# A change to a kernel

A Trainium2 kernel in Tile. Each change is traced through the code before it is run; then its result is given, and at the end why.

## The inputs

From the reference program:

~~~python
D_MODEL = 1024
BATCH = 1
SEQ = 512
DEPTH = 2
GRID_W = 64
D_GROUP = 256
N_GROUPS = 4
D_MIX = N_GROUPS * D_GROUP
HEAD_DIM = 64
CONV_A_WIDTH = 31
CONV_B_WIDTH = 3
SWA_Q_HEADS = D_GROUP // HEAD_DIM
SWA_KV_HEADS = 2
SWA_WINDOW = 128
SWA_BLOCK = 128
NA_HEADS = D_GROUP // HEAD_DIM
NA_KH_MAX = 8
NA_KW = 16
ROPE_THETA = 10000.0
EPS = 1e-6
NEG_INF = -1e30
SPLIT_SIZES = (
    D_GROUP, D_GROUP, D_GROUP,
    D_GROUP, D_GROUP, D_GROUP, D_GROUP,
    SWA_Q_HEADS * HEAD_DIM, SWA_KV_HEADS * HEAD_DIM,
    SWA_KV_HEADS * HEAD_DIM, D_GROUP,
    NA_HEADS * HEAD_DIM, NA_HEADS * HEAD_DIM,
    NA_HEADS * HEAD_DIM, D_GROUP,
)
D_IN = sum(SPLIT_SIZES)
POOL_GROUPS = 4
POOL_GROUP_DIM = D_MODEL // 16
POOL_WIDTH = POOL_GROUPS * POOL_GROUP_DIM
POOL_WINDOWS = (2, 4, 8, 16)
MLA_HEADS = 8
MLA_NOPE_DIM = D_MODEL // 16
MLA_ROPE_DIM = D_MODEL // 32
MLA_V_DIM = D_MODEL // 16
MLA_Q_RANK = 3 * D_MODEL // 8
MLA_KV_RANK = D_MODEL // 4
Q_BLOCK = 128
LRU_HEADS = 4
def setup_inputs(seed=0):
    out = dict(first_inputs(seed))
    for name, value in second_inputs(seed + 1).items():
        if name != "x":
            out[name + "_2"] = value
    return out
def setup_inputs(seed=0):
    import zlib
    import numpy as np
    out = dict(_drawn_inputs(seed))
    spreads = {}
    factors = {'conv_a_b': 4.096,
     'ln_a_g': 3.239,
     'ln_a_b': 8.0,
     'swa_sink': 8.0,
     'na_rpb': 8.0,
     'g_q_2': 8.0,
     'g_kv_2': 6.788,
     'b_lru_a_2': 48.336,
     'b_lru_x_2': 23.309,
     'b_gate_2': 8.0}
    for name, (base, spread) in spreads.items():
        noise = np.random.default_rng([zlib.crc32(name.encode()), seed]).standard_normal(out[name].shape)
        drawn = base * np.exp(spread * noise) if base else spread * noise
        out[name] = __import__('jax').numpy.asarray(drawn.astype(out[name].dtype))
    for name, factor in factors.items():
        out[name] = (out[name] * factor).astype(out[name].dtype)
    return out
~~~

## The kernel

This version passes the check below. Parts that the changes do not touch are left out, as marked.

~~~python
from contextlib import ExitStack
import numpy as np
import concourse.bass as bass
import concourse.tile as tile
from concourse import mybir
from concourse._compat import with_exitstack
F32 = mybir.dt.float32
F32R = mybir.dt.float32r
I32 = mybir.dt.int32
AF = mybir.ActivationFunctionType
ALU = mybir.AluOpType
AX = mybir.AxisListType
PSUM = bass.MemoryType.PSUM
P = 128
S = 512
D = 1024
KD = D // P
DEPTH = 2
EPS = 1e-6
NEG = -1e30
# ... lines 21 to 26 stand in the diff
    ("norm_g", DEPTH, D), ("conv_a_b", DEPTH, 256), ("ln_a_g", DEPTH, 256), ("ln_a_b", DEPTH, 256),
    ("final_norm_g", 1, D), ("g_mix_2", DEPTH, D), ("pool_scale_2", DEPTH, 256), ("g_q_2", DEPTH, 384),
    ("g_kv_2", DEPTH, 256), ("conv_b_2", DEPTH, 256), ("b_lru_a_2", DEPTH, 256), ("b_lru_x_2", DEPTH, 256),
# ... lines 30 to 42 left out
def two_blocks(ctx: ExitStack, tc: tile.TileContext, g: dict):
    nc = tc.nc
    V, A, G, T = nc.vector, nc.scalar, nc.gpsimd, nc.tensor
    cst = ctx.enter_context(tc.tile_pool(name="cst", bufs=1))
    wp = ctx.enter_context(tc.tile_pool(name="wp", bufs=1))
    ap_ = ctx.enter_context(tc.tile_pool(name="act", bufs=1))
    ps = ctx.enter_context(tc.tile_pool(name="ps", bufs=1, space=PSUM))
    cnt = [0]
    def uniq(n):
        cnt[0] += 1
        return f"{n}_{cnt[0]}"
    def work(n="w", shape=(P, S), dt=F32):
        return ap_.tile(list(shape), dt, tag="work", name=uniq(n), bufs=WORK)
    def gate(n="g", shape=(P, S), dt=F32):
        return ap_.tile(list(shape), dt, tag="gate", name=uniq(n), bufs=16)
    def hl(n="hl"):
        return ap_.tile([P, S], F32R, tag="hl", name=uniq(n), bufs=32)
    def small(n="s", dt=F32):
        return ap_.tile([P, 8], dt, tag="small", name=uniq(n), bufs=24)
    def mmps(n="mm"):
        return ps.tile([P, S], F32, tag="mm", name=uniq(n), bufs=3)
    def auxps(n="aux"):
        return ps.tile([P, S], F32, tag="aux", name=uniq(n), bufs=1)
    def scps(n="sc"):
        return ps.tile([P, S], F32, tag="sc", name=uniq(n), bufs=2)
    def tps(n="t"):
        return ps.tile([P, S], F32, tag="t", name=uniq(n), bufs=1)
    def ops(n="o"):
        return ps.tile([P, S], F32, tag="o", name=uniq(n), bufs=1)
    x = [ap_.tile([P, S], F32, tag=f"x{k}", name=f"x{k}", bufs=1) for k in range(KD)]
    vec = cst.tile([P, NVEC], F32, name="vec")
# ... lines 74 to 83 left out
    ones = cst.tile([P, P], F32, name="ones")
    G.memset(ones, 1.0)
    mean256 = cst.tile([P, P], F32, name="mean256")
    G.memset(mean256, 1.0 / 256)
    ident_r = cst.tile([P, P], F32R, name="ident_r")
    def split(src, hi, lo, scale=None, n=None):
        if scale is None:
            A.activation(hi, src, AF.Copy)
            V.tensor_tensor(lo, src, hi.bitcast(F32), op=ALU.subtract)
        else:
            A.activation(hi, src, AF.Copy, scale=scale)
            V.scalar_tensor_tensor(lo, src, scale, hi.bitcast(F32), op0=ALU.mult, op1=ALU.subtract)
    def split_tile(src, scale=None, n="h"):
        hi, lo = hl(n + "h"), hl(n + "l")
        split(src, hi, lo, scale)
# ... lines 99 to 108 stand in the diff
        return h, l
    def mm3(out, terms):
        n = len(terms)
        for i, ((wh, wl), (xh, xl)) in enumerate(terms):
            T.matmul(out, lhsT=wh, rhs=xh, start=(i == 0), stop=False)
            T.matmul(out, lhsT=wh, rhs=xl, start=False, stop=False)
            T.matmul(out, lhsT=wl, rhs=xh, start=False, stop=(i == n - 1))
    def gemm(dram, xs, out=None, w=None):
        kk = len(xs)
        h, l = w or weights(dram, kk, P)
        out = mmps() if out is None else out
        mm3(out, [((h[:, k, :], l[:, k, :]), xs[k]) for k in range(kk)])
        return out
    def token_sums(parts):
        p = auxps("ss")
        for i, t in enumerate(parts):
            T.matmul(p, lhsT=ones, rhs=t, start=(i == 0), stop=(i == len(parts) - 1))
# ... lines 126 to 136 left out
        V.tensor_scalar(y.bitcast(I32), v.bitcast(I32), 1, None, op0=ALU.arith_shift_right)
        V.tensor_scalar(y.bitcast(I32), y.bitcast(I32), -1.0, float(0x5F3759DF), op0=ALU.mult, op1=ALU.add)
        for _ in range(3):
# ... lines 140 to 146 left out
        V.tensor_tensor(yl, y, yh.bitcast(F32), op=ALU.subtract)
# ... lines 148 to 157 left out
    class SumSq:
        def __init__(self, eng=G):
            self.acc, self.last, self.eng = None, None, eng
        def add(self, src, scale=1.0):
            sq = work("sq")
            A.activation(sq, src, AF.Square, scale=scale)
            if self.last is not None:
                if self.acc is None:
                    self.acc = self.last
                else:
                    new = work("sqa")
# ... lines 169 to 171 left out
        def parts(self, at_once=False):
            if self.acc is None:
                return [self.last]
            if at_once:
                return [self.acc, self.last]
            new = work("sqa")
            V.tensor_tensor(new, self.acc, self.last, op=ALU.add)
            return [new]
    def transpose_into(out, in_):
        T.matmul(out, lhsT=in_, rhs=ident, is_transpose=True, start=True, stop=True)
    def rope_sums(t, pm, cos, sin):
        rot = auxps("rot")
        T.matmul(rot, lhsT=pm, rhs=t, start=True, stop=True)
        a, b = work("ra"), work("rb")
        V.tensor_tensor(a, t, cos, op=ALU.mult)
        V.tensor_tensor(b, rot, sin, op=ALU.mult)
        return a, b
# ... lines 189 to 237 stand in the diff
        t = work("tz")
        A.activation(t, z, AF.Tanh, scale=0.5)
        zz = work("zz")
        V.scalar_tensor_tensor(zz, t, 1.0, z, op0=ALU.add, op1=ALU.mult)
        return zz
    def scaled(p, R, n="e", alloc=work):
        t = alloc(n)
        V.tensor_tensor(t, p, R, op=ALU.mult)
        return t
    first_w = weights(g["w_in"][0, CQ], KD, P)
    for k in range(1, KD):
# ... lines 249 to 252 left out
    for k in range(KD):
        xs.append(split_tile(x[k], col("norm_g", 0, k), "x"))
        sq.add(x[k])
    hvec = cst.tile([P, NVEC], F32, name="hvec")
    V.tensor_scalar(hvec, vec, 0.5, None, op0=ALU.mult)
# ... lines 258 to 261 left out
    A.activation(ident_r, ident, AF.Copy)
    R = rstd_of(sq.parts(), D)
    pm64 = const("pm64", (P, P))
# ... lines 265 to 270 stand in the diff
    V.tensor_scalar(hvec, vec, 0.5, None, op0=ALU.mult)
    def hcol(name, l, c):
# ... lines 273 to 275 left out
    A.activation(ident_r, ident, AF.Copy)
    R = rstd_of(sq.parts(), D)
    pm64 = const("pm64", (P, P))
    pm32 = const("pm32", (P, P))
    swa_mask = const("swa_mask", (P, 3 * P))
    mla_mask = const("mla_mask", (P, 4 * P))
    sink = cst.tile([P, 2 * 4], F32, name="sink")
# ... lines 283 to 305 stand in the diff
        nc.gpsimd.dma_start(out=cos, in_=g["cos64"])
        nc.gpsimd.dma_start(out=sin, in_=g["sin64"])
        def proj(c):
            return gemm(g["w_in"][l, c], xs)
# ... lines 310 to 337 stand in the diff
                                   op0=ALU.mult, op1=ALU.add)
        for c in range(2):
            v = scaled(proj(AV + c), R, "av")
            t = work("avt")
            A.activation(t, v, AF.Tanh, scale=0.5)
            u = scaled(proj(AU + c), R, "au")
            pad = ap_.tile([P, S + 30], F32, tag="pad", name=uniq("pad"), bufs=3)
            G.memset(pad[:, :15], 0.0)
            G.memset(pad[:, S + 15 :], 0.0)
            V.scalar_tensor_tensor(pad[:, 15 : S + 15], t, 1.0, u, op0=ALU.add, op1=ALU.mult)
            acc = ap_.tile([P, S], F32, tag="hc", name=uniq("hc"), bufs=2)
            V.tensor_scalar(acc, pad[:, 0:S], hcol("conv_a_w", l, c * 31), col("conv_a_b", l, c),
                            op0=ALU.mult, op1=ALU.add)
# ... lines 351 to 411 stand in the diff
                V.scalar_tensor_tensor(acc, pad[:, k : k + S], col("conv_b_w", l, c * 3 + k), acc,
                                       op0=ALU.mult, op1=ALU.add)
            bg = scaled(proj(BB + c), R, "bb")
            V.tensor_tensor(bg, acc, bg, op=ALU.mult)
# ... lines 416 to 437 stand in the diff
            mu = auxps("mu")
            for c in range(2):
                T.matmul(mu, lhsT=mean256, rhs=hc[c], start=(c == 0), stop=(c == 1))
            ssq = SumSq()
            for c in range(2):
                V.tensor_tensor(hc[c], hc[c], mu, op=ALU.subtract)
                ssq.add(hc[c])
            rl = rstd_of(ssq.parts(), 256)
            for c in range(2):
                V.tensor_tensor(hc[c], hc[c], rl, op=ALU.mult)
                t = work("lnt")
                A.activation(t, hc[c], AF.Tanh, bias=hcol("ln_a_b", l, c), scale=hcol("ln_a_g", l, c))
# ... lines 450 to 473 stand in the diff
        nxs = []
        for m in range(KD):
# ... lines 476 to 478 left out
            if last:
                V.tensor_scalar(x[m], x[m], col("final_norm_g", 0, m), None, op0=ALU.mult)
                sqf.add(x[m])
                nxs.append(split_tile(x[m], col("g_mix_2", 0, m), "x"))
            else:
                nxs.append(split_tile(x[m], col("norm_g", l + 1, m), "x"))
        xs = nxs
        v1 = mean_eps(token_sums(sq.parts()), D)
        if not last:
            R = spread(rsqrt(v1))
        else:
            v2 = small("v2")[:, :4]
            V.tensor_scalar(v2, token_sums(sqf.parts()), 1.0 / D, None, op0=ALU.mult)
            V.scalar_tensor_tensor(v2, v1, EPS, v2, op0=ALU.mult, op1=ALU.add)
            R = spread(rsqrt(v2))
            R1 = spread(rsqrt(v1))
            for m in range(KD):
                V.tensor_tensor(x[m], x[m], R1, op=ALU.mult)
    cos = ap_.tile([P, S], F32, tag="cos", name=uniq("cos"), bufs=1)
    sin = ap_.tile([P, S], F32, tag="sin", name=uniq("sin"), bufs=1)
    nc.gpsimd.dma_start(out=cos, in_=g["cos32"])
    nc.gpsimd.dma_start(out=sin, in_=g["sin32"])
    o, w = VCOL["lru_lambda_2"]
    lam = vec[:, o : o + DEPTH * w]
    nl = DEPTH * w
    sp4 = cst.tile([P, nl], F32, name="sp4")
    t0, t1, t2, t3 = (cst.tile([P, nl], F32, name=f"spt{i}") for i in range(4))
    A.activation(t0, lam, AF.Abs)
    A.activation(t0, t0, AF.Exp, scale=-1.0)
    V.tensor_scalar(t1, t0, 2.0, None, op0=ALU.add)
    V.reciprocal(t1, t1)
    V.tensor_tensor(t1, t0, t1, op=ALU.mult)
    V.tensor_tensor(t2, t1, t1, op=ALU.mult)
    V.memset(t3, 1.0 / 19)
    for k in range(17, 0, -2):
        V.tensor_tensor(t3, t3, t2, op=ALU.mult)
        V.tensor_scalar(t3, t3, 1.0 / k, None, op0=ALU.add)
    V.tensor_tensor(t3, t3, t1, op=ALU.mult)
    V.tensor_scalar(t0, lam, -1.0, 0.0, op0=ALU.mult, op1=ALU.max)
    V.scalar_tensor_tensor(sp4, t3, 2.0, t0, op0=ALU.mult, op1=ALU.add)
    V.tensor_scalar(sp4, sp4, 4.0, None, op0=ALU.mult)
    invc = cst.tile([P, 2, 16], F32, name="invc")
    nc.gpsimd.dma_start(out=invc, in_=g["invc"])
    bd = {}
    for l in range(DEPTH):
        for n in ("w_pool_grp_2", "w_lru_a_2", "w_lru_x_2"):
            for c in range(2):
                if l == 0:
                    bd[n, c] = cst.tile([P, P], F32, name=f"bd_{n}_{c}")
                    G.memset(bd[n, c], 0.0)
    for l in range(DEPTH):
        for n in ("w_pool_grp_2", "w_lru_a_2", "w_lru_x_2"):
            for c in range(2):
                for j in range(2):
                    nc.gpsimd.dma_start(out=bd[n, c][64 * j : 64 * j + 64, 64 * j : 64 * j + 64], in_=g[n][l, 2 * c + j])
        def proj(c):
            return gemm(g["w_in_2"][l, c], xs)
        ql, sqq = [], SumSq()
        for c in range(3):
            t = scaled(proj(2 + c), R, "ql")
            sqq.add(t)
            ql.append(split_tile(t, col("g_q_2", l, c), "q"))
        Rq = rstd_of(sqq.parts(), 384)
        kl, sqk = [], SumSq()
        for c in range(2):
            t = scaled(proj(5 + c), R, "kl")
            sqk.add(t)
            kl.append(t)
        Rk = rstd_of(sqk.parts(), 256)
        ckv = []
        for c in range(2):
            t = work("ckv")
            V.tensor_tensor(t, kl[c], Rk, op=ALU.mult)
            ckv.append(split_tile(t, col("g_kv_2", l, c), "c"))
        kr = scaled(proj(7), R, "kr")
        krr = work("krr")
        rope(kr, pm32, cos, sin, krr)
        v = []
        for tt in range(4):
            v.append(ap_.tile([P, S], F32, tag="hc", name=uniq("v"), bufs=2) if tt < 2 else work("v"))
        vh, vl = weights(g["w_v"][l], 2, S)
        for tt in range(4):
            p = mmps("vps")
            mm3(p, [((ckv[k][0][:, tt * P : (tt + 1) * P], ckv[k][1][:, tt * P : (tt + 1) * P]), (vh[:, k, :], vl[:, k, :]))
                    for k in range(2)])
            A.activation(v[tt], p, AF.Copy)
        q, kt, qr = {}, {}, {}
        def qk(c):
            for j in range(2):
                q[2 * c + j], kt[2 * c + j] = gate("q"), gate("k")
            if c % 2 == 0:
                t = scaled(gemm(g["w_q"][l, 4 + c // 2], ql), Rq, "qr")
                qr[c // 2] = rope_sums(t, pm32, cos, sin)
            for j in range(2):
                r0 = 64 * (c % 2) + 32 * j
                V.tensor_tensor(q[2 * c + j][64:96], qr[c // 2][0][r0 : r0 + 32], qr[c // 2][1][r0 : r0 + 32], op=ALU.add)
            p = gemm(g["w_q"][l, c], ql)
            for j in range(2):
                V.tensor_tensor(q[2 * c + j][0:64], p[64 * j : 64 * j + 64], Rq[64 * j : 64 * j + 64], op=ALU.mult)
            p = gemm(g["w_k"][l, c], ckv)
            for j in range(2):
                A.activation(kt[2 * c + j][0:64], p[64 * j : 64 * j + 64], AF.Copy)
                G.tensor_copy(kt[2 * c + j][64:96], krr[64:96])
# ... lines 582 to 591 stand in the diff
        ypool = {}
        def pool(c):
            pu = ap_.tile([P, S + 30], F32, tag="pad", name=uniq("padp"), bufs=3)
            G.memset(pu[:, :16], 0.0)
            V.tensor_tensor(pu[:, 16 : S + 16], proj(c), R, op=ALU.mult)
            cur = pu
            mixed = work("mixed")
            w = 1
            wins = (2, 4) if c == 0 else (8, 16)
            while w < wins[1]:
                nxt = ap_.tile([P, S + 30], F32, tag="pad", name=uniq("padd"), bufs=3)
                G.memset(nxt[:, :16], 0.0)
                V.tensor_tensor(nxt[:, 16 : S + 16], cur[:, 16 : S + 16], cur[:, 16 - w : S + 16 - w], op=ALU.add)
                cur = nxt
                w *= 2
                for j in range(2):
                    if w == wins[j]:
                        r0 = 64 * j
                        V.tensor_tensor(mixed[r0 : r0 + 64, 0:16], cur[r0 : r0 + 64, 16:32], invc[r0 : r0 + 64, c, :],
                                        op=ALU.mult)
                        V.tensor_scalar(mixed[r0 : r0 + 64, 16:], cur[r0 : r0 + 64, 32 : S + 16], 1.0 / w, None,
                                        op0=ALU.mult)
            V.tensor_tensor(mixed, mixed, pu[:, 16 : S + 16], op=ALU.subtract)
            p = auxps("pool")
            T.matmul(p, lhsT=bd["w_pool_grp_2", c], rhs=mixed, start=True, stop=True)
            t = work("yp")
            A.activation(t, p, AF.Copy, scale=col("pool_scale_2", l, c))
            ypool[c] = split_tile(t, None, "yp")
        ylru, lru = {}, {}
        def lru_in(c):
            pu = ap_.tile([P, S + 30], F32, tag="pad", name=uniq("padl"), bufs=3)
            G.memset(pu[:, :3], 0.0)
            V.tensor_tensor(pu[:, 3 : S + 3], proj(8 + c), R, op=ALU.mult)
            u = work("u")
            V.tensor_scalar(u, pu[:, 0:S], col("conv_w_2", l, c * 4), col("conv_b_2", l, c), op0=ALU.mult, op1=ALU.add)
            for k in range(1, 4):
                V.scalar_tensor_tensor(u, pu[:, k : k + S], col("conv_w_2", l, c * 4 + k), u, op0=ALU.mult, op1=ALU.add)
            p = auxps("ga")
            T.matmul(p, lhsT=bd["w_lru_a_2", c], rhs=u, start=True, stop=True)
            tr = work("tr")
            A.activation(tr, p, AF.Tanh, bias=hcol("b_lru_a_2", l, c), scale=0.5)
            p = auxps("gx")
            T.matmul(p, lhsT=bd["w_lru_x_2", c], rhs=u, start=True, stop=True)
            ti = work("ti")
            A.activation(ti, p, AF.Tanh, bias=hcol("b_lru_x_2", l, c), scale=0.5)
            V.scalar_tensor_tensor(ti, ti, 1.0, u, op0=ALU.add, op1=ALU.mult)
            V.tensor_scalar(tr, tr, 1.0, sp4[:, 2 * l + c : 2 * l + c + 1], op0=ALU.add, op1=ALU.mult)
            a = work("a")
            A.activation(a, tr, AF.Exp, scale=-1.0)
            A.activation(tr, tr, AF.Tanh)
            a2 = work("a2")
            A.activation(a2, a, AF.Square)
            V.scalar_tensor_tensor(a2, a2, 1.0, tr, op0=ALU.add, op1=ALU.mult)
            lru[c] = (a, a2, ti)
        def lru_scan():
            for c in range(2):
                a2 = lru[c][1]
                A.activation(a2, a2, AF.Sqrt, scale=0.25)
            for c in range(2):
                a, a2, ti = lru[c]
                V.tensor_tensor(ti, ti, a2, op=ALU.mult)
                V.tensor_tensor_scan(a2, a, ti, 0.0, op0=ALU.mult, op1=ALU.add)
                ylru[c] = split_tile(a2, None, "yl")
        tg1 = {}
        def gate_of(i, m, alloc):
            lg = scaled(proj(10 + 8 * i + m), R, "lg")
            t = alloc("tg")
            A.activation(t, lg, AF.Tanh, bias=hcol("b_gate_2", l, 8 * i + m), scale=0.5)
            return t
        def early_gate(m):
            tg1[m] = gate_of(1, m, gate)
        def heads():
            qk(0)
            yield
            qk(1)
            yield
# ... lines 668 to 678 stand in the diff
            h, lo = weights(g["w_br"][l, m], 8, P)
            acc = None
            for i, k0, ops_ in ((0, 0, ypool), (2, 6, ylru), (1, 2, yo)):
                p = mmps("br")
                mm3(p, [((h[:, k0 + k, :], lo[:, k0 + k, :]), ops_[k]) for k in range(len(ops_))])
                t = work("mgt")
                V.scalar_tensor_tensor(t, tg[i], 1.0, p, op0=ALU.add, op1=ALU.mult)
                if acc is None:
# ... lines 687 to 689 left out
            hi, lo = gate("mh", dt=F32R), gate("ml", dt=F32R)
            split(acc, hi, lo)
            mg.append((hi, lo))
# ... lines 693 to 700 left out
        V.tensor_tensor(rf, rf, rf, op=ALU.mult)
# ... lines 702 to 705 left out
        for qt in range(4):
            f = []
            for c in range(8):
# ... lines 709 to 712 left out
                hi, lo = gate("fh", dt=F32R), gate("fl", dt=F32R)
# ... lines 714 to 727 left out
        R = rstd_of(sq.parts(l == DEPTH - 1), D)
    for m in range(KD):
        ot = work("out")
# ... lines 731 to 770 left out
def _layout(a):
    d = {"xT": a["x"][0].T, "vec": _pack(a)}
    heads = [64 * h + i for h in SWA_ORDER for i in range(64)]
# ... lines 774 to 777 left out
    rows = np.arange(D)
# ... lines 779 to 781 left out
    pad = np.concatenate([a["na_rpb"], np.full((DEPTH, 4, 15, 1), NEG, np.float32)], axis=3)
    qr, qc = np.arange(P)[:, None] // 16, np.arange(P)[:, None] % 16
    rows, cols = [], []
# ... lines 785 to 821 left out
~~~

## The check

Each version is built for the chip and then run in the instruction-level simulator with its race detector on. The run must end, and the outputs must be finite and agree with the reference within bounds. A version can fail by a data race, a semaphore race, a deadlock, NaN or inf, wrong values, a read of memory that it has not written, or a refusal by the build. The simulator fills memory that was never written with NaN and refuses most reads of bytes that still belong to an earlier tile. Tile gives a tile its slot at its first write; tiles of one tag take their slots in the order in which the code first writes them, while other ready work may be reordered; a deadlock over slots is found when the kernel is built.

## Change 1, to the kernel above

~~~diff
--- before.py
+++ after.py
@@ -21,6 +21,8 @@
 FLOOR = -3.0e38
 CH = 1024
 WORK = 9
+PROBS = 2
+RAW, WBUF = 2, 2
 AU, AV, AZ, BB, BC, BX, BZ, CQ, CK, CV, CZ, DQ, DK, DV, DZ = 0, 2, 4, 6, 8, 10, 12, 14, 16, 17, 18, 20, 22, 24, 26
 SWA_ORDER = (0, 2, 1, 3)
 _VECS = [
@@ -99,10 +101,10 @@
         return hi, lo
     def weights(dram, kk, m):
         n = kk * m
-        raw = wp.tile([P, CH], F32, tag="raw", name=uniq("raw"), bufs=2)
+        raw = wp.tile([P, CH], F32, tag="raw", name=uniq("raw"), bufs=RAW)
         nc.sync.dma_start(out=raw[:, :n], in_=dram)
-        hi = wp.tile([P, CH], F32R, tag="whi", name=uniq("whi"), bufs=3)
-        lo = wp.tile([P, CH], F32R, tag="wlo", name=uniq("wlo"), bufs=3)
+        hi = wp.tile([P, CH], F32R, tag="whi", name=uniq("whi"), bufs=WBUF)
+        lo = wp.tile([P, CH], F32R, tag="wlo", name=uniq("wlo"), bufs=WBUF)
         split(raw[:, :n], hi[:, :n], lo[:, :n])
         h = hi[:, :n].rearrange("p (k m) -> p k m", k=kk)
         l = lo[:, :n].rearrange("p (k m) -> p k m", k=kk)
@@ -189,49 +191,78 @@
     def rope(t, pm, cos, sin, out):
         a, b = rope_sums(t, pm, cos, sin)
         V.tensor_tensor(out, a, b, op=ALU.add)
-    def softmax_pv(qs, ks, mask_of, key_blocks, v_of, scale, out, out_rows, nq, sinks=None):
-        for i in range(nq):
-            b0, b1 = key_blocks(i)
+    class Probs:
+        def __init__(self, keys):
+            self.keys = keys
+            self.off = [0]
+            for b0, b1 in keys:
+                self.off.append(self.off[-1] + (b1 - b0) * P)
+        def rows(self, i):
+            return self.p[:, self.off[i] : self.off[i + 1]]
+        def block(self, i, b):
+            o = self.off[i] + (b - self.keys[i][0]) * P
+            return self.p[:, o : o + P]
+        def softmax(self, score, mask_of, scale, sinks=None):
+            self.p = ap_.tile([P, 10 * P], F32, tag="prob", name=uniq("p"), bufs=PROBS)
+            m, sm = small("m")[:, :4], small("sm")[:, :4]
+            for i, (b0, b1) in enumerate(self.keys):
+                sc = scps()
+                n = (b1 - b0) * P
+                score(sc[:, :n], i, b0, b1)
+                V.tensor_tensor_reduce(out=self.rows(i), in0=sc[:, :n], in1=mask_of(i), scale=1.0, scalar=FLOOR,
+                                       op0=ALU.add, op1=ALU.max, accum_out=m[:, i : i + 1])
+                if i == 1:
+                    yield
+            nm = small("nm")[:, :4]
+            if sinks is None:
+                V.tensor_scalar(nm, m, -scale, None, op0=ALU.mult)
+            else:
+                V.tensor_scalar(nm, m, -scale, sinks[1], op0=ALU.mult, op1=ALU.min)
+            yield
+            for i in range(4):
+                A.activation(self.rows(i), self.rows(i), AF.Exp, bias=nm[:, i : i + 1], scale=scale,
+                             accum_out=sm[:, i : i + 1])
+            if sinks is not None:
+                es = small("es")[:, :4]
+                A.activation(es, nm, AF.Exp, bias=sinks[0])
+                V.tensor_tensor(sm, sm, es, op=ALU.add)
+            rs = small("rs")[:, :4]
+            V.reciprocal(rs, sm)
+            for i in range(4):
+                A.activation(self.rows(i), self.rows(i), AF.Copy, scale=rs[:, i : i + 1])
+            yield
+    def pv_blocks(pr, v, out):
+        for i, (b0, b1) in enumerate(pr.keys):
             n = (b1 - b0) * P
-            heads = len(qs)
-            m = small("m")
-            us = []
-            for h in range(heads):
-                sc = scps()
-                T.matmul(sc[:, :n], lhsT=qs[h][:, i * P : (i + 1) * P], rhs=ks[h][:, b0 * P : b1 * P],
-                         start=True, stop=True)
-                u = ap_.tile([P, S], F32, tag="prob", name=uniq("u"), bufs=4)
-                V.tensor_tensor_reduce(out=u[:, :n], in0=sc[:, :n], in1=mask_of(h, i), scale=1.0, scalar=FLOOR,
-                                       op0=ALU.add, op1=ALU.max, accum_out=m[:, h : h + 1])
-                us.append(u)
-            nm = small("nm")
-            if sinks is None:
-                V.tensor_scalar(nm[:, :heads], m[:, :heads], -scale, None, op0=ALU.mult)
+            pt = tps()
+            for b in range(b0, b1):
+                transpose_into(pt[:, (b - b0) * P : (b - b0 + 1) * P], pr.block(i, b))
+            pts = ap_.tile([P, S], F32, tag="pth", name=uniq("pt"), bufs=2)
+            A.activation(pts[:, :n], pt[:, :n], AF.Copy)
+            for b in range(b0, b1):
+                T.matmul(out[:, i * P : (i + 1) * P], lhsT=v(b), rhs=pts[:, (b - b0) * P : (b - b0 + 1) * P],
+                         start=(b == b0), stop=(b == b1 - 1))
+            if i % 2:
+                yield
+    def pv_band(pr, v, out):
+        for n, b in enumerate((1, 3, 2, 0)):
+            q0, q1 = max(b - 1, 0), min(b + 2, 4)
+            w = (q1 - q0) * P
+            pt = tps()
+            for i in range(q0, q1):
+                transpose_into(pt[:, (i - q0) * P : (i - q0 + 1) * P], pr.block(i, b))
+            hi = ap_.tile([P, S], F32R, tag="pth", name=uniq("pth"), bufs=2)
+            lo = ap_.tile([P, S], F32R, tag="ptl", name=uniq("ptl"), bufs=2)
+            split(pt[:, :w], hi[:, :w], lo[:, :w])
+            vv = v(b)
+            if b == 3:
+                T.matmul(out[:, 3 * P :], lhsT=vv, rhs=hi[:, P:w], start=True, stop=False)
+                T.matmul(out[:, 2 * P : 3 * P], lhsT=vv, rhs=hi[:, :P], start=False, stop=False)
             else:
-                V.scalar_tensor_tensor(nm[:, :heads], m[:, :heads], -scale, sinks[1], op0=ALU.mult, op1=ALU.min)
-            sm = small("sm")
-            for h in range(heads):
-                A.activation(us[h][:, :n], us[h][:, :n], AF.Exp, bias=nm[:, h : h + 1], scale=scale,
-                             accum_out=sm[:, h : h + 1])
-            if sinks is not None:
-                es = small("es")
-                V.tensor_tensor(es[:, :heads], nm[:, :heads], sinks[0], op=ALU.add)
-                A.activation(es[:, :heads], es[:, :heads], AF.Exp)
-                V.tensor_tensor(sm[:, :heads], sm[:, :heads], es[:, :heads], op=ALU.add)
-            rs = small("rs")
-            V.reciprocal(rs[:, :heads], sm[:, :heads])
-            for h in range(heads):
-                A.activation(us[h][:, :n], us[h][:, :n], AF.Copy, scale=rs[:, h : h + 1])
-                pt = tps()
-                for b in range(b1 - b0):
-                    transpose_into(pt[:, b * P : (b + 1) * P], us[h][:, b * P : (b + 1) * P])
-                pts = ap_.tile([P, S], F32, tag="probT", name=uniq("pt"), bufs=2)
-                A.activation(pts[:, :n], pt[:, :n], AF.Copy)
-                o = out[h][out_rows[h] : out_rows[h] + 64, i * P : (i + 1) * P]
-                for b in range(b1 - b0):
-                    T.matmul(o, lhsT=v_of(h, b0 + b), rhs=pts[:, b * P : (b + 1) * P],
-                             start=(b == 0), stop=(b == b1 - b0 - 1))
-            yield
+                T.matmul(out[:, q0 * P : q1 * P], lhsT=vv, rhs=hi[:, :w], start=(n == 0), stop=False)
+            T.matmul(out[:64, q0 * P : q1 * P], lhsT=vv[:, :64], rhs=lo[:, :w], start=False, stop=(n == 3))
+            if n % 2:
+                yield
     def gated(z_ps, R):
         z = work("z")
         V.tensor_tensor(z, z_ps, R, op=ALU.mult)
@@ -265,6 +296,8 @@
     swa_mask = const("swa_mask", (P, 3 * P))
     sink = cst.tile([P, 2 * 4], F32, name="sink")
     nc.sync.dma_start(out=sink, in_=g["sink"].to_broadcast([P, 8]))
+    nsink = cst.tile([P, 2 * 4], F32, name="nsink")
+    V.tensor_scalar(nsink, sink, -1.0, None, op0=ALU.mult)
     pm32 = const("pm32", (P, P), nc.gpsimd)
     mla_mask = const("mla_mask", (P, 4 * P), nc.gpsimd)
     hvec = cst.tile([P, NVEC], F32, name="hvec")
@@ -283,23 +316,25 @@
     nc.gpsimd.dma_start(out=sink, in_=g["sink"].to_broadcast([P, 8]))
     nsink = cst.tile([P, 2 * 4], F32, name="nsink")
     V.tensor_scalar(nsink, sink, -1.0, None, op0=ALU.mult)
-    def weave(main, fillers, taps=(), per=0):
-        fillers, taps = iter(fillers), iter(taps)
-        def some():
-            f = next(fillers, None)
-            if f is not None:
-                f()
-            for _ in range(per):
-                t = next(taps, None)
-                if t is not None:
-                    t()
-            return f is not None
-        for _ in main:
-            some()
-        while some():
-            pass
-        for t in taps:
-            t()
+    class Side:
+        def __init__(self, pieces):
+            self.pieces, self.got = dict(pieces), {}
+            self.order = [n for n, _ in pieces]
+        def __getitem__(self, name):
+            if name not in self.got:
+                self.got[name] = self.pieces[name]()
+            return self.got[name]
+        def beside(self, main, steps, taps=(), per=0):
+            taps = iter(taps)
+            done = 0
+            for n, _ in enumerate(main):
+                while done < len(self.order) and done * steps <= n * len(self.order):
+                    self[self.order[done]]
+                    done += 1
+                for _ in range(per):
+                    next(taps, lambda: None)()
+            for name in self.order:
+                self[name]
     for l in range(DEPTH):
         cos = ap_.tile([P, S], F32, tag="cos", name=uniq("cos"), bufs=1)
         sin = ap_.tile([P, S], F32, tag="sin", name=uniq("sin"), bufs=1)
@@ -310,28 +345,67 @@
         y = [None] * 8
         def finish_y(c, src):
             y[c] = split_tile(src, None, "y")
-        def transposed(t, n):
+        def values(t, alloc, n):
             tp = tps()
             for b in range(4):
                 transpose_into(tp[:, b * P : (b + 1) * P], t[:, b * P : (b + 1) * P])
-            v = gate(n)
-            A.activation(v, tp, AF.Copy)
-            return v
+            tp = tp.rearrange("p (b w) -> p b w", b=4)
+            out = []
+            for j in range(2):
+                v = alloc(n)
+                vv = v.rearrange("p (b w) -> p b w", b=4)
+                split(tp[:, :, 64 * j : 64 * j + 64], vv[:, :, :64], vv[:, :, 64:])
+                out.append(v)
+            return out
+        def queries(t, alloc, n):
+            out = []
+            for j in range(2):
+                q = alloc(n)
+                a, b = slice(64 * j, 64 * j + 64), slice(64 - 64 * j, 128 - 64 * j)
+                split(t[a], q[a], q[b])
+                out.append(q)
+            return out
+        def keys(t, alloc, n):
+            kh = alloc(n)
+            A.activation(kh, t, AF.Copy)
+            out = [kh]
+            for j in range(2):
+                k = alloc(n)
+                a, b = slice(64 * j, 64 * j + 64), slice(64 - 64 * j, 128 - 64 * j)
+                V.tensor_tensor(k[a], t[a], kh[a].bitcast(F32), op=ALU.subtract)
+                A.activation(k[b], t[a], AF.Copy)
+                out.append(k)
+            return out
+        def band(i):
+            return max(i - 1, 0), min(i + 2, 4)
+        band_keys = [band(i) for i in range(4)]
+        def scores(q, k, j):
+            a = slice(64 * j, 64 * j + 64)
+            def f(out, i, b0, b1):
+                qi, bs = slice(i * P, (i + 1) * P), slice(b0 * P, b1 * P)
+                T.matmul(out, lhsT=q[j][a, qi], rhs=k[0][a, bs], start=True, stop=False)
+                T.matmul(out, lhsT=q[j][:, qi], rhs=k[1 + j][:, bs], start=False, stop=True)
+            return f
+        def swa_m(i):
+            b0, b1 = band(i)
+            return swa_mask[:, (b0 - i + 1) * P : (b1 - i + 1) * P]
+        def halves(o, dst, rows):
+            u = work("oh")
+            A.activation(u[rows], o[64:], AF.Copy)
+            V.tensor_tensor(dst[rows], o[:64], u[rows], op=ALU.add)
+        def g32(n):
+            return gate(n, dt=F32R)
         cq = []
         for c in range(2):
             t = scaled(gemm(g["w_in"][l, CQ + c], xs, w=first_w if l + c == 0 else None), R, "cq")
-            r = gate("cqr")
+            r = work("cqr")
             rope(t, pm64, cos, sin, r)
-            cq.append(r)
+            cq.append(queries(r, hl, "cqx"))
         t = scaled(proj(CK), R, "ck")
-        ck = gate("ckr")
-        rope(t, pm64, cos, sin, ck)
-        cv = transposed(scaled(proj(CV), R, "cv"), "cvt")
-        def swa_keys(i):
-            return max(i - 1, 0), min(i + 2, 4)
-        def swa_m(h, i):
-            b0, b1 = swa_keys(i)
-            return swa_mask[:, (b0 - i + 1) * P : (b1 - i + 1) * P]
+        r = work("ckr")
+        rope(t, pm64, cos, sin, r)
+        ck = keys(r, hl, "ckx")
+        cv = values(scaled(proj(CV), R, "cv"), hl, "cvx")
         hc, taps = [], []
         def tap(acc, pad, c, k):
             V.scalar_tensor_tensor(acc, pad[:, k : k + S], hcol("conv_a_w", l, c * 31 + k), acc,
@@ -351,61 +425,61 @@
             for k in range(1, 31):
                 taps.append(lambda acc=acc, pad=pad, c=c, k=k: tap(acc, pad, c, k))
             hc.append(acc)
-        def swa():
+        def swa(side):
             for c in range(2):
-                o = ops()
-                sl = [SWA_ORDER[2 * c + j] for j in (0, 1)]
-                sk, nsk = small("sk"), small("nsk")
-                for j in (0, 1):
-                    V.tensor_copy(sk[:, j : j + 1], sink[:, 4 * l + sl[j] : 4 * l + sl[j] + 1])
-                    V.tensor_scalar(nsk[:, j : j + 1], sink[:, 4 * l + sl[j] : 4 * l + sl[j] + 1], -1.0, None, op0=ALU.mult)
-                yield from softmax_pv([cq[c][64 * j : 64 * j + 64] for j in (0, 1)], [ck[64 * j : 64 * j + 64] for j in (0, 1)],
-                                      swa_m, swa_keys, lambda h, b: cv[:, b * P + 64 * h : b * P + 64 * h + 64],
-                                      0.125, [o, o], [0, 64], 4, (sk[:, :2], nsk[:, :2]))
-                yt = work("yc")
-                V.tensor_tensor(yt, o, zc[c], op=ALU.mult)
-                finish_y(4 + c, yt)
-        def scaled_tiles(p, n, alloc=work):
-            t = alloc(n)
+                ot = work("oc")
+                for j in range(2):
+                    h = 4 * l + SWA_ORDER[2 * c + j]
+                    pr = Probs(band_keys)
+                    yield from pr.softmax(scores(cq[c], ck, j), swa_m, 0.125, (sink[:, h : h + 1], nsink[:, h : h + 1]))
+                    o = ops()
+                    yield from pv_band(pr, lambda b: cv[j][:, b * P : (b + 1) * P], o)
+                    halves(o, ot, slice(64 * j, 64 * j + 64))
+                V.tensor_tensor(ot, ot, side["zc", c], op=ALU.mult)
+                finish_y(4 + c, ot)
+        def scaled_tiles(p, n):
+            t = work(n)
             V.tensor_tensor(t.rearrange("p (j r c) -> p r j c", j=4, r=8), p.rearrange("p (r j c) -> p r j c", j=4, r=8),
                             R.rearrange("p (r j c) -> p r j c", j=4, r=8), op=ALU.mult)
             return t
-        def scaled_keys(p):
-            t = scaled_tiles(p, "dkr")
-            k = gate("dk")
-            A.activation(k, t, AF.Copy, scale=0.125)
-            return k
-        def na_m(c):
-            def f(h, j):
-                mid, ends = bm[2 * c + h]
-                return ends[:, :256] if j == 0 else ends[:, 256:] if j == 3 else mid[:, :384]
-            return f
-        def na():
+        def na(side):
             for c in range(2):
-                o = ops()
-                yield from softmax_pv([dq[c][64 * j : 64 * j + 64] for j in (0, 1)], [dk[c][64 * j : 64 * j + 64] for j in (0, 1)],
-                                      na_m(c), swa_keys, lambda h, b, c=c: dv[c][:, b * P + 64 * h : b * P + 64 * h + 64],
-                                      1.0, [o, o], [0, 64], 4)
+                ot = work("od")
+                for j in range(2):
+                    mid, ends = side["bias", c][j]
+                    pr = Probs(band_keys)
+                    yield from pr.softmax(scores(side["dq", c], side["dk", c], j),
+                                          lambda i: ends[:, :256] if i == 0 else ends[:, 256:] if i == 3 else mid[:, :384], 1.0)
+                    o = ops()
+                    dv = side["dv", c]
+                    yield from pv_band(pr, lambda b: dv[j][:, b * P : (b + 1) * P], o)
+                    halves(o, ot, slice(64 * j, 64 * j + 64))
                 yt = work("yd")
-                V.tensor_tensor(yt.rearrange("p (r j c) -> p r j c", j=4, r=8), o.rearrange("p (j r c) -> p r j c", j=4, r=8),
-                                zd[c].rearrange("p (r j c) -> p r j c", j=4, r=8), op=ALU.mult)
+                V.tensor_tensor(yt.rearrange("p (r j c) -> p r j c", j=4, r=8), ot.rearrange("p (j r c) -> p r j c", j=4, r=8),
+                                side["zd", c].rearrange("p (r j c) -> p r j c", j=4, r=8), op=ALU.mult)
                 finish_y(6 + c, yt)
-        dq, dk, dv, bm = {}, {}, {}, {}
-        zc, zd, za, xb, cb, hb = {}, {}, {}, {}, {}, {}
-        def set_(d, c, f):
-            def go():
-                d[c] = f()
-            return go
-        def bias(h):
-            mid, ends = gate("bmid"), gate("bends")
-            nc.gpsimd.dma_start(out=mid[:, :384], in_=g["rpb"][l, h, :, :384])
-            nc.gpsimd.dma_start(out=ends, in_=g["rpb"][l, h, :, 384:])
-            bm[h] = (mid, ends)
+        def biases(c):
+            out = []
+            for h in (2 * c, 2 * c + 1):
+                mid, ends = gate("bmid"), gate("bends")
+                nc.gpsimd.dma_start(out=mid[:, :384], in_=g["rpb"][l, h, :, :384])
+                nc.gpsimd.dma_start(out=ends, in_=g["rpb"][l, h, :, 384:])
+                out.append((mid, ends))
+            return out
+        def scaled_keys(c):
+            t = scaled_tiles(proj(DK + c), "dkr")
+            A.activation(t, t, AF.Copy, scale=0.125)
+            return keys(t, g32, "dk")
         def conv_b(c):
+            xb = scaled(proj(BX + c), R, "bx")
+            cb = scaled(proj(BC + c), R, "bc")
             pad = ap_.tile([P, S + 30], F32, tag="pad", name=uniq("padb"), bufs=3)
             G.memset(pad[:, :1], 0.0)
             G.memset(pad[:, S + 1 : S + 2], 0.0)
-            V.tensor_tensor(pad[:, 1 : S + 1], cb[c], xb[c], op=ALU.mult)
+            V.tensor_tensor(pad[:, 1 : S + 1], cb, xb, op=ALU.mult)
+            return pad
+        def gate_b(c):
+            pad = side["xb", c]
             acc = work("convb")
             V.tensor_scalar(acc, pad[:, 0:S], col("conv_b_w", l, c * 3), None, op0=ALU.mult)
             for k in range(1, 3):
@@ -416,22 +490,8 @@
             return bg
         def finish_b(c):
             zz = gated(proj(BZ + c), R)
-            yt = work("yb")
-            V.tensor_tensor(yt, hb[c], zz, op=ALU.mult)
-            finish_y(2 + c, yt)
-        def biases(h):
-            bias(h)
-            bias(h + 1)
-        def z_of(d, c, first):
-            return set_(d, c, lambda: gated(proj(first + c), R))
-        def operands(c):
-            return [
-                set_(dq, c, lambda: scaled_tiles(proj(DQ + c), "dq", gate)),
-                set_(dk, c, lambda: scaled_keys(proj(DK + c))),
-                set_(dv, c, lambda: transposed(scaled_tiles(proj(DV + c), "dvT"), "dv")),
-            ]
-        fill = [z_of(zc, 0, CZ), lambda: biases(0), z_of(zc, 1, CZ)] + operands(0)
-        fill += [lambda: biases(2), z_of(zd, 0, DZ)] + operands(1) + [z_of(zd, 1, DZ)]
+            V.tensor_tensor(zz, side["hb", c], zz, op=ALU.mult)
+            finish_y(2 + c, zz)
         def layer_norm():
             for t in taps:
                 t()
@@ -450,24 +510,27 @@
                 V.tensor_scalar(hc[c], hc[c], hcol("ln_a_g", l, c), hcol("ln_a_b", l, c), op0=ALU.mult, op1=ALU.add)
                 V.scalar_tensor_tensor(hc[c], t, 1.0, hc[c], op0=ALU.add, op1=ALU.mult)
         def finish_a(c):
+            side["ln", 0]
             zz = gated(proj(AZ + c), R)
-            yt = work("ya")
-            V.tensor_tensor(yt, hc[c], zz, op=ALU.mult)
-            finish_y(c, yt)
-        fill.append(layer_norm)
-        for c in range(2):
-            fill += [
-                set_(xb, c, lambda c=c: scaled(proj(BX + c), R, "bx")),
-                set_(cb, c, lambda c=c: scaled(proj(BC + c), R, "bc")),
-                set_(hb, c, lambda c=c: conv_b(c)),
-                lambda c=c: finish_b(c),
-            ]
-        fill += [lambda: finish_a(0), lambda: finish_a(1)]
+            V.tensor_tensor(zz, hc[c], zz, op=ALU.mult)
+            finish_y(c, zz)
+        made = {
+            "zc": lambda c: gated(proj(CZ + c), R),
+            "bias": biases,
+            "dq": lambda c: queries(scaled_tiles(proj(DQ + c), "dq"), g32, "dq"),
+            "dk": scaled_keys,
+            "dv": lambda c: values(scaled_tiles(proj(DV + c), "dv"), g32, "dv"),
+            "zd": lambda c: gated(proj(DZ + c), R),
+            "xb": conv_b, "hb": gate_b, "yb": finish_b, "ya": finish_a, "ln": lambda c: layer_norm(),
+        }
+        order = ["zc0", "bias0", "dq0", "zc1", "dk0", "dv0", "xb0", "hb0", "yb0", "zd0", "bias1", "dq1", "dk1", "dv1", "ln0",
+                 "xb1", "hb1", "zd1", "yb1", "ya0", "ya1"]
+        side = Side([((n[:-1], int(n[-1])), lambda n=n: made[n[:-1]](int(n[-1]))) for n in order])
         taps = iter(taps)
         def attention():
-            yield from swa()
-            yield from na()
-        weave(attention(), fill, taps, 5)
+            yield from swa(side)
+            yield from na(side)
+        side.beside(attention(), 8 * 5, taps, 3)
         sq = SumSq()
         last = l == DEPTH - 1
         sqf = SumSq() if last else None
@@ -582,10 +645,12 @@
         yo = []
         def mla(c):
             o = ops()
-            yield from softmax_pv([q[2 * c + j][:96] for j in (0, 1)], [kt[2 * c + j][:96] for j in (0, 1)],
-                                  lambda h, i: mla_mask[:, (3 - i) * P :], lambda i: (0, i + 1),
-                                  lambda h, b: v[b][:, (2 * c + h) * 64 : (2 * c + h) * 64 + 64],
-                                  96 ** -0.5, [o, o], [0, 64], 4)
+            for h in (2 * c, 2 * c + 1):
+                def score(out, i, b0, b1):
+                    T.matmul(out, lhsT=q[h][:96, i * P : (i + 1) * P], rhs=kt[h][:96, b0 * P : b1 * P], start=True, stop=True)
+                pr = Probs([(0, i + 1) for i in range(4)])
+                yield from pr.softmax(score, lambda i: mla_mask[:, (3 - i) * P :], 96 ** -0.5)
+                yield from pv_blocks(pr, lambda b: v[b][:, 64 * h : 64 * h + 64], o[64 * (h % 2) : 64 * (h % 2) + 64])
             ot = work("ot")
             A.activation(ot, o, AF.Copy)
             yo.append(split_tile(ot, None, "o"))
@@ -668,11 +733,13 @@
             for c in range(4):
                 for i, _ in enumerate(mla(c)):
                     yield
-                    if i == 1 and c < 2:
+                    if i == 4 and c < 2:
                         qk(c + 2)
                         yield
-        weave(heads(), [lambda: pool(0), lambda: pool(1), lambda: lru_in(0), lambda: lru_in(1), lru_scan]
-              + [lambda m=m: early_gate(m) for m in range(KD)])
+        pieces = [(("pool", 0), lambda: pool(0)), (("pool", 1), lambda: pool(1)), (("lru", 0), lambda: lru_in(0)),
+                  (("lru", 1), lambda: lru_in(1)), (("scan", 0), lru_scan)]
+        pieces += [(("gate", m), lambda m=m: early_gate(m)) for m in range(KD)]
+        Side(pieces).beside(heads(), 44)
         mg = []
         for m in range(KD):
             tg = {0: gate_of(0, m, work), 2: gate_of(2, m, work), 1: tg1[m]}
~~~

### Trace

1. The hunks in order:
 - Constants: PROBS=2, RAW=2, WBUF=2.
 - `weights`: tags `whi`/`wlo` go from 3 slots to 2.
 - `softmax_pv` becomes `Probs`, `pv_blocks` and `pv_band`. Tag `prob` is now 2 tiles of 10*P, and `pth` and `ptl` have 2 slots each. PSUM tags `sc`, `t` and `o` are used.
 - A `nsink` constant is added, and `weave` becomes `Side`.
 - `values`, `queries` and `keys` build F32R high/low operands in `hl` (32 slots) or `gate` (16).
 - `swa` and `na` run one head at a time. `halves` adds the two partition halves of `o`.
 - Conv B, layer norm and A outputs become named pieces, scheduled over 40 steps.
 - `mla` uses `Probs` with `pv_blocks`. The last weave becomes `Side(...).beside(heads(), 44)`.

2. Space. The old `prob` (4 x 2 KiB) and `probT` (2 x 2 KiB) took 12 KiB. The new `prob` takes 2 x 5 KiB, and `pth` plus `ptl` take 8 KiB, so 18 KiB. The weights give back 2 x 4 KiB. The net is about -2 KiB. PSUM stays at 3+1+2+1+1 = 8 banks.

3. `Probs` offsets. Band keys are (0,2),(0,3),(1,4),(2,4), so `off` = 0, 256, 640, 1024, 1280. MLA keys have 1+2+3+4 = 10 blocks. Both end exactly at 10*P. `rows(i)` is written for every i by `tensor_tensor_reduce` before Exp reads it, and columns 0 to 3 of `m` and `sm` are all written. The sink term is exp(nm + sink) through `bias=sinks[0]`, and `nm` is min(-scale*m, -sink): the same mathematics as before.

4. Does the packed score product pair the right terms? For j=1, a = 64:128 and b = 0:64. `queries` puts high in q[a] and low in q[b]. `keys` puts low in k[a] and a rounded copy of t[a] in k[b]. The full 128-row matmul gives qhi*klo + qlo*khi, and the first matmul gives qhi*khi. The start=True and start=False pair covers the same columns of one `sc` bank, so accumulation holds there. All 128 partitions of q and k[1+j] are written.

5. `values`: each 128-column block of v[j] holds 64 high and then 64 low columns. With `vv` stationary, out[:64] gets vhi*p and out[64:] gets vlo*p. `halves` copies o[64:] to SBUF and adds o[:64], so its VectorE instruction has one PSUM input. That is within the rule for PSUM reads.

6. Slots of `hl`. The start of attention holds xs 16 + cq 4 + ck 3 + cv 2 = 25. y4 comes after head 1 (27), then cq[0] goes (25). yb0 is piece 8, at n=16 (27). y5 makes 29, then 7 go (22). The remaining five y pairs bring it to 32. It fits.

7. Slots of `gate`. bias0, dq0, dk0 and dv0 hold 4+2+3+2 = 11. bias1 at n=20 makes 15. By n=21 head 4 has finished its scores, which frees two bias tiles, dq0[0] and dk0[1], leaving 11; dq1 makes 13. dk1 at n=23 makes 16. After n=24 dv0[0] is free (15), and dv1 at n=25 asks for 17. Does this lock? The second dv1 tile waits for readers such as the i=2,3 scores of head 5. Those need only `sc` slots and a `prob` tile that already has its slot. They do not depend on dv1, so they can go ahead as ready work. No cycle is seen.

8. `pad` has 3 slots. The two conv A pads finish with the taps (60 taps at 3 a step, about n=20). xb0 takes the third at n=12, and xb1 comes at n=29, after `ln0`. Names are met: `gate_b` reads `side["xb", c]`, `finish_b` reads `side["hb", c]`, and `finish_a` forces `ln`.

9. `pv_band`, by hand, on the single bank of `o` (512 fp32 columns).
 - n=0, b=1: q0=0, q1=3. `start=(n == 0)` writes columns 0:384, clearing the bits and then setting them there. The low matmul adds on partitions 0:64.
 - n=1, b=3: q0=2, q1=4, w=256. `T.matmul(out[:, 3 * P :], lhsT=vv, rhs=hi[:, P:w], start=True, stop=False)` writes columns 384:512 on all 128 partitions.
 What does that second start=True clear? The Trainium skill, PSUM page, states that a `first_mm` matmul clears the written-bits of the whole 2 KiB bank in every quadrant it writes, not only of its own columns. The bits of columns 0:384 therefore go clear in all four quadrants, while the data of b=1 stays.
 - Next, `out[:, 2 * P : 3 * P]` with start=False finds clear bits and overwrites. Key block 1's share of query block 2 is lost.
 - n=2, b=2: q0=1, q1=4. Columns 128:256 are clear, so they are overwritten and key block 1's share of query block 1 is lost. Columns 256:512 have set bits and add.
 - n=3, b=0: q0=0, q1=2. Columns 0:128 are clear, so they are overwritten and key block 1's share of query block 0 is lost. Columns 128:256 add.
 Query block 3 comes out whole, since it needs only keys 2 and 3.

10. Can issue order rescue this? The matmuls are all on TensorE, whose matmuls complete in program order, and Tile gives two TensorE instructions on one bank of one tile queue order, so the loss happens on every schedule. No read falls between them. The remaining data is finite: overwritten sums, no NaN.

11. `pv_blocks`, for comparison. Each i writes its own 128 columns and finishes its group before the next start=True, so the clear hits only completed sums. The second head uses partitions 64:128, other quadrants. MLA keeps its values. The transposes into `pt` never accumulate. `mm3` and the score pair each open one group per bank.

12. Size of the loss. Query blocks 0, 1 and 2 of all eight SWA and NA heads lose the value contribution of key block 1. For block 1 that is the diagonal block of its own window. These outputs feed y[4] to y[7] in both layers, well beyond rounding.

13. Weighing. The slot overflow in step 7 is only a possible stall with an independent way out. The lost partial sums in step 9 are certain on a chip, where the written-bits are cleared per bank. One doubt is whether the simulator clears them over the bank or only over the written columns; under the second reading, the bits would let all four key blocks add. The forecast is finite but wrong outputs.

Verdict before the run: it gives wrong values (chance of passing: 27 in 100).

### Result

The version deadlocked.

~~~text
DeadlockException: Deadlock detected!
Tile padp_2330_10734 (needed by I-10735, InstMemset from kernel.py::660) is waiting for a slot of tag 'pad' of pool 'act' (bufs=3); all of that tag's slots are held by padd_2302_10646, padd_2303_10651, padp_2296_10611.
Tile o_1331_5779 (needed by I-5825, InstMatmult from kernel.py::243) is waiting for a slot of tag 'o' of pool 'ps' (bufs=1); all of that tag's slots are held by o_1235_5419.
Tile a2_1323_5750 (needed by I-5751, InstActivation from kernel.py::708) is waiting for a slot of tag 'work' of pool 'act' (bufs=9); all of that tag's slots are held by a2_1298_5656, a_1322_5747, krr_1176_5209, ra_1277_5563, rb_1278_5564, ti_1321_5743, tr_1319_5739, v_1182_5219, v_1183_5220.
Tile t_1351_5842 (needed by I-5843, InstMatmult from kernel.py::183) is waiting for a slot of tag 't' of pool 'ps' (bufs=1); all of that tag's slots are held by t_1349_5833.
Tile pt_1350_5837 (needed by I-5838, InstActivation from kernel.py::241) is waiting for a slot of tag 'pth' of pool 'act' (bufs=2); all of that tag's slots are held by pt_1346_5823, pt_1348_5829.
Tile mm_1383_5962 (needed by I-5963, InstMatmult from kernel.py::115) is waiting for a slot of tag 'mm' of pool 'ps' (bufs=3); all of that tag's slots are held by mm_1356_5859, mm_1366_5900, mm_1370_5918.
Tile sc_1409_6074 (needed by I-6075, InstMatmult from kernel.py::650) is waiting for a slot of tag 'sc' of pool 'ps' (bufs=2); all of that tag's slots are held by sc_1401_6033, sc_1402_6036.
Tile whi_1422_6126 (needed by I-6128, InstActivation from kernel.py::93) is waiting for a slot of tag 'whi' of pool 'wp' (bufs=2); all of that tag's slots are held by whi_1381_5958, whi_1404_6041.
Tile p_1398_6030 (needed by I-6035, InstCustomDveAnt from kernel.py::212) is waiting for a slot of tag 'prob' of pool 'act' (bufs=2); all of that tag's slots are held by p_1332_5780, p_1371_5929.
[cut]
~~~

## Trying a fix

Tag `work` has 9 slots, all held in layer 0 of the second block. `krr`, two `v`, and `ra_1277`, `rb_1278` of `qk(2)` take five. `lru_in(1)` holds `tr`, `ti`, `a` and asks for `a2_1323`. `a2_1298` of `lru_in(0)` remains: its split needs `hl`, where the first `yo` pair comes earlier; that pair needs `ot`, queued in `work` behind `a2_1323`. `beside(heads(), 44)` set this off: 13 pieces over 44 steps put `lru_in(1)` at n=11 and `lru_scan` at n=14, after `qk(2)` and `mla(0)`. The printed list is cut. The repair must put both LRU inputs and the scan before `qk(2)`; forcing five pieces there leaves the gates spread. Step 9's lost sums are mended too: one full-width start, zero-padded.

~~~diff
--- before.py
+++ after.py
@@ -256,9 +256,9 @@
             split(pt[:, :w], hi[:, :w], lo[:, :w])
             vv = v(b)
-            if b == 3:
-                T.matmul(out[:, 3 * P :], lhsT=vv, rhs=hi[:, P:w], start=True, stop=False)
-                T.matmul(out[:, 2 * P : 3 * P], lhsT=vv, rhs=hi[:, :P], start=False, stop=False)
+            if n == 0:
+                A.activation(hi[:, w:], pt[:, :P], AF.Copy, scale=0.0)
+                T.matmul(out, lhsT=vv, rhs=hi, start=True, stop=False)
             else:
-                T.matmul(out[:, q0 * P : q1 * P], lhsT=vv, rhs=hi[:, :w], start=(n == 0), stop=False)
+                T.matmul(out[:, q0 * P : q1 * P], lhsT=vv, rhs=hi[:, :w], start=False, stop=False)
             T.matmul(out[:64, q0 * P : q1 * P], lhsT=vv[:, :64], rhs=lo[:, :w], start=False, stop=(n == 3))
             if n % 2:
@@ -735,4 +735,6 @@
                     yield
                     if i == 4 and c < 2:
+                        for name in rest.order[:5]:
+                            rest[name]
                         qk(c + 2)
                         yield
@@ -740,5 +742,6 @@
                   (("lru", 1), lambda: lru_in(1)), (("scan", 0), lru_scan)]
         pieces += [(("gate", m), lambda m=m: early_gate(m)) for m in range(KD)]
-        Side(pieces).beside(heads(), 44)
+        rest = Side(pieces)
+        rest.beside(heads(), 44)
         mg = []
         for m in range(KD):
~~~

Before `qk(2)`, `hl` holds 16+6+4+4 = 30, so the first `ylru` pair fits and frees its `a2`. `work` then needs 3+1+4 = 8 once the first scan has run. The second pair and the first `yo` pair wait for `qk(3)`, with about 8 `work` slots used meanwhile. The gates stay below 16. The full-width start gives every column one start under either reading of the bits. The remaining risk is the scheduler running the first scan too late. Chance of passing: 77 in 100.

The patched version stopped with an error in the simulator.

~~~text
RuntimeError: Attempt to read from psum tensor o_145_690 but that data is in the middle of an accumulation group. 
~~~

### A second try, on top of the first

The slot cause held: the build now completes and the simulator runs, so the deadlock is gone and another fault shows. `o_145_690` is an `o` tile of layer 0's band attention, which `halves` reads as `o[64:]` and `o[:64]` over all 512 columns. In `pv_band` every `hi` matmul has stop=False. Only the last `lo` matmul stops, at n=3, on `out[:64, 0:256]`. Partitions 64:128 never get a stop, and they got none in the change either; the first patch mended the start alone. The repair must close the group over all that `halves` reads. At n=3, `lo` goes first, and `hi`, zero-padded from 256 to 512 columns, closes all partitions and columns. `pv_blocks` stops each range it starts, and the score pair does likewise.

~~~diff
--- before.py
+++ after.py
@@ -256,10 +256,13 @@
             split(pt[:, :w], hi[:, :w], lo[:, :w])
             vv = v(b)
-            if n == 0:
-                A.activation(hi[:, w:], pt[:, :P], AF.Copy, scale=0.0)
-                T.matmul(out, lhsT=vv, rhs=hi, start=True, stop=False)
+            if n == 3:
+                T.matmul(out[:64, q0 * P : q1 * P], lhsT=vv[:, :64], rhs=lo[:, :w], start=False, stop=False)
+            if n in (0, 3):
+                A.activation(hi[:, w:], pt[:, : S - w], AF.Copy, scale=0.0)
+                T.matmul(out, lhsT=vv, rhs=hi, start=(n == 0), stop=(n == 3))
             else:
                 T.matmul(out[:, q0 * P : q1 * P], lhsT=vv, rhs=hi[:, :w], start=False, stop=False)
-            T.matmul(out[:64, q0 * P : q1 * P], lhsT=vv[:, :64], rhs=lo[:, :w], start=False, stop=(n == 3))
+            if n < 3:
+                T.matmul(out[:64, q0 * P : q1 * P], lhsT=vv[:, :64], rhs=lo[:, :w], start=False, stop=False)
             if n % 2:
                 yield
~~~

Both start and stop now cover 128 partitions by 512 columns, so nothing read by `halves` stays open. The pad is 128 columns at n=0 and 256 at n=3, each copied with scale 0 from transposed columns already written, so it adds exact zeros. No tile is added, though slot timing shifts slightly. The remaining risk is a later fault not yet reached, in the values or in another operand. Chance of passing: 82 in 100.

The patched version passed the check.

The run confirms that the build completes with `rest.order[:5]` forced before `qk(2)`, and that the group read by `halves` is now closed; the version was not run on a chip. The patch cures the slot cycle and keeps WORK = 9. It gives up the 44-step spacing for `lru_in(0)`, `lru_in(1)` and `lru_scan`. The first try said that the scan too must come before `qk(2)`; that is stricter than needed, since before the change `weave` ran `lru_scan` right after `qk(2)`, and that version passed. The start half, from step 9, is not proven alone, since no run reached wrong values.

## Why change 1 failed

The rule that decides the deadlock is given by the check: tiles of one tag are first written in code order. In change 1 the wait of `a2_1323` for `qk(3)`, which would free `ra_1277` and `rb_1278`, closes a cycle too, because its `gate` tiles follow the `tg` of the first `early_gate`, at n=17, whose `lg` is a `work` tile behind the waiting one. Before the change, `weave` ran one filler a step, so both `lru_in` pieces came ahead of `qk(2)` and of `ot`.

The second fault was in the change as well. The simulator refuses a read of a PSUM tensor while its accumulation group is open, so a stop has to close the group over what is read. By the Trainium skill's PSUM page the stop flag changes nothing on the hardware, so that half of the patch serves the check. The start half rests on the same page's bank-wide clear: one start, then only adding matmuls.

On a chip. The build stops while the instructions are being ordered, so no program exists and nothing reaches a chip.

The trace in hindsight. No step counted `work` in the second block. Step 1 noted `Side(...).beside(heads(), 44)`, but steps 6 to 8 counted `hl`, `gate` and `pad`, mostly in the first block's attention. Running `done * steps <= n * len(self.order)` with 44 and 13 against `if i == 4 and c < 2` would have placed `lru_in(1)` between `qk(2)` and `qk(3)`. Step 13 weighed no stall but the `gate` question of step 7, so its forecast of wrong values missed the deadlock.

Step 9 went through the starts of `pv_band` by hand but not the stops. Setting `stop=(n == 3)` on `out[:64, q0 * P : q1 * P]` beside the reads of `o[64:]` and `o[:64]` would have shown the open group. Step 9's own finding follows from the bank-wide clear, but no run showed it: the build stopped first, and both tries carried a mended start.

To carry over. When a change re-times filler pieces between the steps of a generator, list for each pool tag the tiles alive at each piece, those kept for a later call included. Then check that what frees them does not come behind the waiting tile in the first-write order of any tag. For each accumulation group, check that no second start falls in its bank and quadrants while the group is still adding, and, for the simulator, that its stops together close it over everything that is read.
